# A change to a kernel

A Trainium2 kernel in raw Bass. Each change is traced through the code before it is run; then its result is given, and at the end why.

## The inputs

From the reference program:

~~~python
D_MODEL = 1024
BATCH = 1
SEQ = 256
DEPTH = 1
GRID_W = 64
NA_HEADS = 8
NA_HEAD_DIM = 64
NA_WIN_ROWS_MAX = 8
NA_WIN_COLS = 16
NA_WIDTH = NA_HEADS * NA_HEAD_DIM
MLA_HEADS = 8
MLA_Q_RANK = 256
MLA_KV_RANK = 128
MLA_NOPE_DIM = 64
MLA_ROPE_DIM = 32
MLA_V_DIM = 64
MLA_QK_DIM = MLA_NOPE_DIM + MLA_ROPE_DIM
MLA_WIDTH = MLA_HEADS * MLA_V_DIM
ROPE_THETA = 10000.0
ATTN_BLOCK = 128
IN_SPLITS = (NA_WIDTH, NA_WIDTH, NA_WIDTH, MLA_Q_RANK, MLA_KV_RANK, MLA_ROPE_DIM, D_MODEL, D_MODEL)
IN_COLS = 3 * NA_WIDTH + MLA_Q_RANK + MLA_KV_RANK + MLA_ROPE_DIM + 2 * D_MODEL
N_EXPERTS = 64
TOP_K = 8
N_GROUPS = 8
TOPK_GROUPS = 4
EXPERT_FF = 256
SHARED_FF = 256
ROUTED_SCALE = 2.5
MOE_CHUNK = 128
EPS = 1e-6
NEG_BIG = -1e30
DEPTH_2 = 2
CTX_LEN = 256
CHUNK = 128
A_HEADS = 4
A_HEAD_DIM = 128
A_W = A_HEADS * A_HEAD_DIM
B_GROUPS = 4
B_GROUP_DIM = 128
B_W = B_GROUPS * B_GROUP_DIM
AB_IN = 3 * A_W + 2 * B_W
AB_OUT = A_W + B_W
C_HEADS = 16
C_KV_HEADS = 4
C_HEAD_DIM = 64
def setup_inputs(seed=0):
    out = dict(first_inputs(seed))
    for name, value in second_inputs(seed + 1).items():
        if name != "x":
            out[name + "_2"] = value
    return out
def setup_inputs(seed=0):
    import zlib
    import numpy as np
    out = dict(_drawn_inputs(seed))
    spreads = {}
    factors = {'g_norm1': 8.0,
     'g_na_q': 8.0,
     'g_na_k': 8.0,
     'na_rpb': 8.0,
     'g_q_lat': 8.0,
     'w_uq': 3.748,
     'g_kv_lat': 8.0,
     'g_mla_q': 8.0,
     'g_mla_k': 8.0,
     'ctx_2': 4.189,
     'norm_g_2': 7.477,
     'ada_b_2': 3.0,
     'v_norm_g_2': 8.0,
     'spatial_b_2': 8.0,
     'sink_logit_2': 8.0,
     'final_g_2': 2.884}
    for name, (base, spread) in spreads.items():
        noise = np.random.default_rng([zlib.crc32(name.encode()), seed]).standard_normal(out[name].shape)
        drawn = base * np.exp(spread * noise) if base else spread * noise
        out[name] = __import__('jax').numpy.asarray(drawn.astype(out[name].dtype))
    for name, factor in factors.items():
        out[name] = (out[name] * factor).astype(out[name].dtype)
    return out
~~~

## The kernel

This version passes the check below. Parts that the changes do not touch are left out, as marked.

~~~python
from contextlib import ExitStack
import numpy as np
import concourse.bass as bass
from concourse import mybir
ALU = mybir.AluOpType
ACT = mybir.ActivationFunctionType
F32 = mybir.dt.float32
BF16 = mybir.dt.bfloat16
F32R = mybir.dt.float32r
I32 = mybir.dt.int32
U32 = mybir.dt.uint32
AXX = mybir.AxisListType.X
P = 128
D = 1024
KT = D // P
T = 256
TT = T // P
# ... lines 18 to 24 left out
SLAB = 2048
RING = 11
# ... lines 27 to 49 left out
    at, out = 0, []
# ... lines 51 to 54 left out
UNITS = units()
UNIT_OF = {r: m for m, (_, ranks_of) in enumerate(UNITS) for r in ranks_of}
LAST = len(UNITS) - 1
# ... lines 58 to 96 left out
    at, out = 0, {}
# ... lines 98 to 106 left out
def build(nc, x_d, ctx_d, consts_d, consts2_d, vecs_d, pos_d, rpb_d, spat_d, router_d, slabs_d, exp_d, out_d):
    with ExitStack() as ctx:
        def sb(name, shape, dt=F32):
            return ctx.enter_context(nc.sbuf_tensor(name, shape, dt))
        sems = {}
        def S(name):
            if name not in sems:
                sems[name] = ctx.enter_context(nc.semaphore(name))
            return sems[name]
        ring = sb("ring", [P, RING, SLAB])
# ... lines 117 to 125 left out
        mod1 = sb("mod1", [P, 48])
# ... lines 127 to 131 left out
        with nc.sbuf_tensor("halves", [P, 2, 2, 1024], F32R) as halves:
# ... lines 133 to 141 left out
        def cc(name, a=0, b=None):
            src, at = (cs, C_AT) if name in C_AT else (cs2, C2_AT)
            lo, hi = at[name]
            if src is cs2 and lo >= DFT_W:
                src, lo, hi = cs_late, lo - DFT_W, hi - DFT_W
            return src[:, lo + a:(hi if b is None else lo + b)]
# ... lines 148 to 176 left out
        acc = ar(7680, 2 * 1024, 2, 1024)
# ... lines 178 to 250 left out
        o2 = ar(6144, 2048, 8, 256)
# ... lines 252 to 255 left out
        with nc.sbuf_tensor("bias_room", [P, 8 * RUN + 1024], F32) as bias_room:
            braw = bias_room[:, 0:8 * RUN].rearrange("p (a b) -> p a b", a=8)
            bmask = bias_room[:, 8 * RUN:8 * RUN + 1024].rearrange("p (a b) -> p a b", a=2)
        with nc.sbuf_tensor("yhalf", [P, 2, 1024], F32R) as yhalf:
# ... lines 260 to 263 left out
        selT = sb("selT", [P, 2, P], F32R)
# ... lines 265 to 268 left out
        bank = [ctx.enter_context(nc.psum_tensor(f"bank{b}", [P, 512], F32)) for b in range(8)]
# ... lines 270 to 273 left out
        def full(eng, name):
            b, n = place[name]
            eng.wait_ge(psum_full[b], n + 1)
        def done(eng, name):
            b, n = place[name]
            eng.wait_ge(psum_done[b], n + 1)
        def bk(name):
            return bank[place[name][0]]
        def emptied(ins, name):
            ins.then_inc(psum_done[place[name][0]], 1)
# ... lines 284 to 286 left out
        def second_in(n):
            return S(f"second_in{slot_of[n]}")
        slabs = []
        slab_end = []
        first_end = {}
        slot_of = []
        room_of = []
# ... lines 294 to 296 left out
        def new_slab(src):
# ... lines 298 to 300 left out
            old = given[0].pop(0) if given else n - RING
# ... lines 302 to 353 left out
        def _(pe):
            mmul = nc.tensor.matmul
            def open_group(name, b):
                if uses[b]:
                    pe.wait_ge(psum_done[b], uses[b])
                place[name] = (b, uses[b])
                uses[b] += 1
                return bank[b]
            def close_group(ins, name):
                ins.then_inc(psum_full[place[name][0]], 1)
            def ask(src):
                return new_slab(src)
            def arrived(n):
                pe.wait_ge(slab_in[slot_of[n]], 16 * loads[n])
                return ring[:, slot_of[n], :]
            def take_slab(src):
                n = ask(src)
                return arrived(n), n
# ... lines 372 to 409 left out
            def rms_sums(name, b, n_tok, tiles=KT, src=None, squared=None):
                o = open_group(name, b)
                for k in range(tiles):
                    if squared:
                        pe.wait_ge(S(squared), k + 1)
                    mm = mmul(o[:, 0:n_tok], ones[:], hT[:, k, 0:n_tok] if src is None else src(k),
                              start=(k == 0), stop=(k == tiles - 1))
                close_group(mm, name)
            def two_sums(tag, name, b, side=0):
                o = open_group(name, b)
                lo, hi = T * side, T * side + T
                pe.wait_ge(S(tag + "_part"), KT - 2)
                mmul(o[:, 0:T], ones[:], hT[:, 0, lo:hi], start=True, stop=False)
                pe.wait_ge(S(tag), KT)
                close_group(mmul(o[:, 0:T], ones[:], hT[:, KT - 1, lo:hi], start=False, stop=True), name)
            def h_tile(name, k):
                pe.wait_ge(S(name), k + 1)
            def eight(n):
                return ring[:, slot_of[n], :].rearrange("p (k c) -> p k c", k=8)
# ... lines 429 to 461 left out
            def pair_of_heads(kind):
# ... lines 463 to 481 left out
                def turn(h):
                    pe.wait_ge(S(kind + "_probs"), h + 1)
                    for j in range(per):
                        name = (kind, "t", h, j)
                        o = open_group(name, 2 + h % 2 if per == 1 else (2, 3, 5)[(2 * h + j) % 3])
                        for kt in range(2):
                            for t in range(TT):
                                at = t * nk + (2 * j + kt) * P
                                mm = nc.tensor.transpose(o[:, 256 * kt + P * t:256 * kt + P * t + P],
                                                         probs(kind, h)[:, at:at + P], cc("ident"))
# ... lines 492 to 527 left out
                values(7)
                ada_fold(2)
            def last_attention(scores, turn, values):
# ... lines 531 to 536 stand in the diff
                        for t in range(4):
                            done(pe, ("v2", t))
                    if i >= 1:
# ... lines 540 to 542 left out
            rms_sums("sum1", 0, 256, squared="sq1")
            pe.wait_ge(S("silu_c"), 1)
            in_at = {}
            def first_inputs(slab, t, ks):
                name = (f"qk{slab}", t)
                if slab not in in_at:
                    in_at[slab] = take_slab(("in", slab))[1]
                o = open_group(name, 2 * slab + t) if ks[0] == 0 else bk(name)
                for k in ks:
                    h_tile("h1", k)
                    mm = mmul(o[:, 0:256], eight(in_at[slab])[:, k, t * P:(t + 1) * P], hT[:, k, 0:256], start=(k == 0), stop=(k == KT - 1))
                if ks[-1] == KT - 1:
# ... lines 555 to 557 left out
            def head_squares(j):
                pe.wait_ge(S("sq_qk"), j + 1)
                o = open_group(("qkn", j), 6 + j % 2)
                close_group(mmul(o[:, 0:256], cc("bones"), sqt[:, j % 2, 0:256], start=True, stop=True), ("qkn", j))
# ... lines 562 to 588 left out
            w, n = take_slab(("in", 3))
# ... lines 590 to 600 left out
            _, n = take_slab(("in", 4))
# ... lines 602 to 724 left out
            for half in range(2):
                wa, na = take_slab(("pna", half))
                wb, nb = take_slab(("pmla", half))
# ... lines 728 to 740 left out
                if half == 0:
                    two_sums("sq3c", "sum3c", 7, side=1)
            for s in range(4):
                w, n = take_slab(("out", s))
# ... lines 745 to 765 left out
            pe.wait_ge(S("sq2"), KT)
# ... lines 767 to 770 left out
            def turn_rows(g, b):
                o = open_group(("tk", g), b)
                for k in range(4):
                    mm = nc.tensor.transpose(o[:, P * k:P * k + P], rows[:, 4 * (g % 2) + k, (g // 2) * P:(g // 2) * P + P], cc("ident"))
                close_group(mm, ("tk", g))
            turn_rows(0, 1)
            done(pe, "rtT")
            o = open_group("rt", 7)
            for t in range(TT):
# ... lines 780 to 788 stand in the diff
            _, ng = take_slab(("shg", 0))
            shared_slab = dict(shg=ng)
            def shared(tag, t, b, ks):
                n = shared_slab[tag]
                o = open_group((tag, t), b) if ks[0] == 0 else bk((tag, t))
                for k in ks:
                    mm = mmul(o[:, 0:T + 1], eight(n)[:, k, t * P:(t + 1) * P], rows[:, k, :], start=(k == 0), stop=(k == KT - 1))
                if ks[-1] == KT - 1:
# ... lines 797 to 804 left out
            mmul(o[:, 0:64], cc("tri"), mask[:, 0, :], start=True, stop=True)
            mmul(o[:, 64:128], ones[:], mask[:, 0, :], start=True, stop=False)
            close_group(mmul(o[:, 64:128], cc("tri"), mask[:, 1, :], start=False, stop=True), "pos")
            shared("shg", 0, 0, range(0, 3))
            def turn_by_expert(name, src):
                o = open_group(name, 6)
                for t in range(TT):
                    mm = nc.tensor.transpose(o[0:64, P * t:P * t + P], src[:, t, :], cc("ident"))
# ... lines 813 to 821 left out
            mmul(o[0:1, 0:64], cc("expert")[0:64, :], perm, start=True, stop=True)
# ... lines 823 to 827 left out
            def gather(j, c):
# ... lines 829 to 835 left out
                n = P * min(2, LAST + 1 - 2 * j)
# ... lines 837 to 842 left out
            def gather_ahead(m, i):
                if 2 * (m // 2 + 1) <= LAST:
# ... lines 845 to 848 left out
            ends(ng, ("shg", 1))
            gather(0, 2)
            pe.wait_ge(S("gates_made"), 1)
# ... lines 852 to 868 stand in the diff
                        first_ones.extend(ask(("exp", r, i)) for i in range(3) for r in UNITS[0][1][i == 0:])
                        held["shu"] = ask(("shu", 0))
                        pe.wait_ge(S("early_in"), 16)
# ... lines 872 to 874 left out
                else:
                    got = [take_slab(("exp", r, j)) for r in UNITS[m][1]]
                return [w.rearrange("p (k c) -> p k c", c=512) for w, _ in got], [n for _, n in got if n is not None]
            def second_halves(ns):
                for n in ns:
                    if halved(slabs[n]):
                        before = sum(halved(slabs[i]) and slot_of[i] == slot_of[n] for i in range(n))
                        pe.wait_ge(second_in(n), 16 * before + 16)
            held, first_ones = {}, []
            def oabc(d, b):
                if d % 2 == 0:
                    held["oab"] = take_slab(("oab", d // 2))[1]
                n = held["oab"]
                o = open_group(("oabc", d), b)
                for j, k in enumerate((4, 5, 6, 7, 0, 1, 2, 3)):
# ... lines 890 to 894 left out
                    mm = mmul(o[:, 0:T], eight(n)[:, k, P * (d % 2):P * (d % 2) + P], y_c[:, k, :], start=(j == 0), stop=(j == KT - 1))
# ... lines 896 to 898 left out
            def channels(o, folds, n):
                mmul(o[:, 0:P], folds[:, n % 2, 0:P], cc("dft_c", 0, P), start=True, stop=True)
                mmul(o[:, P:2 * P], folds[:, n % 2, P:2 * P], cc("dft_c", P, 2 * P), start=True, stop=True)
                return mmul(o[0:1, P:2 * P], folds[:, n % 2, P:P + 1], cc("dft_c", 0, P), start=True, stop=True)
            def tokens(o, at):
                mmul(o[:, 0:T], at[:, 0:P], cc("dft_l", 0, T), start=True, stop=False)
                return mmul(o[:, 0:T], at[:, P:2 * P], cc("dft_l", T, 2 * T), start=False, stop=True)
            def shared_sums(m):
                w, n = take_slab(("shd", 0))
                pe.wait_ge(S("sh_act"), 2)
                for b in range(4):
                    for f in range(2):
                        mm = mmul(bank[b][:, :], shu[:, f, P * (b // 2):P * (b // 2) + P],
# ... lines 912 to 914 left out
            def context_step(m, kind, i, b):
# ... lines 916 to 921 left out
                if kind == "sum":
                    two_sums("sq4c", "sum4c", b, side=1)
# ... lines 924 to 938 left out
                if kind == "z":
# ... lines 940 to 943 left out
                    elif i % 2 == 0:
                        held[kind] = take_slab(("ab", 2 + i // 2))[1]
                    w = first_slab if i < 2 else idle_slab if i in (4, 5) else eight(held[kind])
# ... lines 947 to 951 left out
                elif kind == "v":
                    if i % 2 == 0:
                        held[kind] = take_slab(("ab", i // 2))[1]
                    for k in range(KT):
                        mm = mmul(o[:, 0:256], hT[:, k, T + P * (i % 2):T + P * (i % 2) + P], eight(held[kind])[:, k, :],
# ... lines 957 to 975 left out
            def unit(m):
                kind, ranks_of = UNITS[m]
                parts = slots_of(kind)
                o = open_group(("gu", m), 5)
                for half in range(2):
# ... lines 981 to 1006 left out
                    else:
                        close_group(mm, ("gu", m))
                        for n in ns:
# ... lines 1010 to 1016 stand in the diff
                if m == 0:
                    pe.wait_ge(S("ident_made"), 1)
                for f in range(2):
                    nc.tensor.transpose(o[:, P * f:P * f + P], hid[:, P * f:P * f + P], cc("ident"))
                for t in range(TT):
# ... lines 1022 to 1027 stand in the diff
                    o = open_group(("y", m, c), 6 + c)
                    if c:
                        for n in ns:
# ... lines 1031 to 1038 left out
            for m in range(LAST + 1):
                unit(m)
                if m == LAST - 2:
                    pe.wait_ge(S("listed"), 1)
                    more = pe.value_load(more_i[0:1, 0:1], min_val=0, max_val=MORE // UN)
            spare.extend(given[0][0:3 * UN])
            def more_tokens(m):
                def arrived(j, u):
                    pe.wait_ge(S("more_in"), 192 * m + 192)
                    return ring[:, slot_of[spare[UN * j + u]], :].rearrange("p (k c) -> p k c", c=512)
                pe.wait_ge(S("more_on_vector"), 7 * m + 1)
                for half in range(2):
                    if half:
                        pe.wait_ge(S("more_on_scalar"), 6 * m + 1)
                    for d in range(4 * half, 4 * half + 4):
                        for t in range(TT):
                            for q in range(2):
                                mm = mmul(bank[4][:, P * (d % 4):P * (d % 4) + P], halves[:, q, t, P * d:P * d + P],
                                          picked[:, t, 0:P], start=(t == 0 and q == 0), stop=(t == 1 and q == 1))
                    mm.then_inc(S("more_on_tensor"), 1)
                for t in range(TT):
                    for u in range(UN):
                        mm = mmul(bank[6][64 * u:64 * u + 64, 0:3], chosen[0][:, t, 64 * u:64 * u + 64], gnow[:, t, u, :], start=(t == 0), stop=(t == 1))
                mm.then_inc(S("more_on_tensor"), 1)
                pe.wait_ge(S("more_on_scalar"), 6 * m + 2)
                for half in range(2):
                    w = [arrived(half, u) for u in range(UN)]
                    for k in range(KT // 2):
                        kk = KT // 2 * half + k
                        for u in range(UN):
                            mm = mmul(bank[5][64 * u:64 * u + 64, :], xg_of(0, kk)[:, 64 * u:64 * u + 64], w[u][:, k, :], start=(kk == 0), stop=(kk == KT - 1))
                mm.then_inc(S("more_on_tensor"), 1)
                pe.wait_ge(S("more_on_vector"), 7 * m + 3)
                for f in range(2):
                    nc.tensor.transpose(bank[6][:, P * f:P * f + P], hid[:, P * f:P * f + P], cc("ident"))
                for t in range(TT):
                    mm = mmul(bank[6][:, 2 * P + P * t:3 * P + P * t], chosen[0][:, t, :], identb, start=True, stop=True)
# ... lines 1076 to 1078 left out
                for c in range(2):
                    for f in range(2):
                        for u in range(UN):
                            mm = mmul(bank[6 + c][64 * u:64 * u + 64, :], aT[:, f, 64 * u:64 * u + 64], w[u][:, 2 * c + f, :], start=(f == 0), stop=(f == 1))
                    mm.then_inc(S("more_on_tensor"), 1)
                pe.wait_ge(S("more_on_vector"), 7 * m + 7)
                for b in range(4):
                    for q in range(3):
                        mm = mmul(bank[b][:, :], selT_more[:, b // 2, :], yparts_more[:, q, 512 * (b % 2):512 * (b % 2) + 512], start=False, stop=False)
# ... lines 1088 to 1094 left out
            def context_keys(t, b, ks=range(KT)):
                if t == 0 and ks[0] == 0:
                    arrived(ck)
                o = open_group(("k2c", t), b) if ks[0] == 0 else bk(("k2c", t))
                for k in ks:
                    if t == 0:
                        h_tile("h4c", k)
# ... lines 1102 to 1118 stand in the diff
                tok_tiles(f"vab{s}", ("ab", s), 2, [6, 7], ready="h3" if s == 0 else None)
            def z_tile(i, n):
                o = open_group(("z", i), 3 + i % 2)
                for k in range(KT):
                    mm = mmul(o[:, 0:T], eight(n)[:, k, (i % 2) * P:(i % 2 + 1) * P], hT[:, k, 0:T], start=(k == 0), stop=(k == KT - 1))
# ... lines 1124 to 1132 left out
            def over_chunk(h):
                pe.wait_ge(S("v_norm"), 2)
                o = open_group(("sp", h), 1 + h % 2)
                for t in range(TT):
                    mm = mmul(o[:, P * t:P * t + P], vtok[:, t, P * h:P * h + P], spat[:, h, :], start=True, stop=True)
                close_group(mm, ("sp", h))
            for i in range(16):
                if i % 2 == 0:
                    _, n = take_slab(("ab", 2 + i // 2))
# ... lines 1142 to 1150 left out
            for d in range(KT):
                if d % 2 == 0:
                    _, n = take_slab(("oab", d // 2))
                o = open_group(("oabx", d), 3 + d % 2)
                for j, k in enumerate((4, 5, 6, 7, 0, 1, 2, 3)):
# ... lines 1156 to 1160 left out
                    mm = mmul(o[:, 0:T], eight(n)[:, k, P * (d % 2):P * (d % 2) + P], zT[:, k, 0:T], start=(j == 0), stop=(j == KT - 1))
# ... lines 1162 to 1164 left out
            _, cv = take_slab(("cin", 1))
            tok_tile(("v2", 2), cv, 2, 3)
            two_sums("sq4", "sum4", 5)
# ... lines 1168 to 1175 left out
                    pe.wait_ge(S("rope2"), 10)
                if s in (1, 2):
                    c_pairs[0](s - 1)
# ... lines 1179 to 1187 stand in the diff
                    name = ("rows", t, d // 4)
                    if d % 4 == 0:
                        open_group(name, 4 + 2 * t + d // 4)
# ... lines 1191 to 1204 stand in the diff
                        to_tokens(2 * s + t - 3)
                ends(n, ("oc", 2 * s + 1))
            pe.wait_ge(S("sq5_part"), KT - 2)
# ... lines 1208 to 1212 left out
                close_group(mmul(bk(("sum5", t))[:, 0:1], hT[:, KT - 1, P * t:P * t + P], ones[:, 0:1], start=False, stop=True), ("sum5", t))
            to_tokens(6)
            to_tokens(7)
# ... lines 1216 to 1222 stand in the diff
                if r not in expert_of:
                    if not expert_of:
                        full(sp, "sum2")
                        sp.dma_start(idle_slab, slabs_d[slabs_at["ab"] + 4].rearrange("p (k c) -> p k c", k=8)).then_inc(S("idle_in"), 16)
                        sp.wait_ge(S("ordered"), 1)
                    expert_of[r] = sp.value_load(order[0:1, r:r + 1], min_val=0, max_val=E - 1)
                return expert_of[r]
            def given_back(end):
                if end[0] in ("ada_read", "ada_side", "gu_half", "gu_quarter", "shared_summed"):
                    sp.wait_ge(S(end[0]), end[1])
                else:
                    full(sp, end)
            def load(n):
                slot, old = slot_of[n], room_of[n]
                src = slabs[n]
                room = ring[:, slot, :]
                if src[0] == "exp":
                    w = exp_d[expert(src[1]), src[2]]
                else:
                    w = slabs_d[slabs_at[src[0]] + src[1]]
                if halved(src):
# ... lines 1244 to 1252 stand in the diff
                    sp.dma_start(room, w).then_inc(slab_in[slot], 16)
                if old is not None and slab_end[old] == ("pm", 7) and not early:
                    early.append(n)
                    done(sp, ("na", "s", 7))
                    sp.dma_start(keys_room[:, :], exp_d[expert(UNITS[0][1][0]), 0]).then_inc(S("early_in"), 16)
                if old is not None and slab_end[old] == ("wo", 7):
                    done(sp, ("wo", 7))
                    sp.dma_start(first_slab, slabs_d[slabs_at["ab"] + 2].rearrange("p (k c) -> p k c", k=8)).then_inc(S("first_in"), 16)
            sp.dma_start(xT[:, 0, :, :], x_d).then_inc(S("x_in"), 16)
            for n in range(more0):
                load(n)
            sp.wait_ge(S("listed"), 1)
            more = sp.value_load(more_i[0:1, 0:1], min_val=0, max_val=MORE // UN)
            with sp.If(more > 0):
                for n in spare:
                    given_back(slab_end[n])
                with sp.Fori(0, more) as m:
                    sp.wait_ge(S("more_done"), m + 1)
                    for u in range(UN):
                        r = sp.value_load(ranks[0:1, bass.ds(UN * m + u, 1)], min_val=0, max_val=E)
                        e = sp.value_load(order[0:1, bass.ds(r, 1)], min_val=0, max_val=E - 1)
                        for j in range(3):
                            for h in range(2):
                                sp.dma_start(ring[:, slot_of[spare[UN * j + u]], 1024 * h:1024 * h + 1024], exp_d[e, j, :, 1024 * h:1024 * h + 1024]).then_inc(S("more_in"), 16)
            sp.wait_ge(S("more_done"), more + 1)
            for n in range(more0, len(slabs)):
                load(n)
            sp.wait_ge(S("left_out"), 1)
            sp.dma_start(out_d[0, :, 0:512], outs[:, 0, 0:512]).then_inc(S("stored_left"), 16)
            sp.wait_ge(S("right_out"), 1)
            sp.dma_start(out_d[0, :, 512:1024], outs[:, 0, 512:1024]).then_inc(S("stored_left"), 16)
            sp.wait_ge(S("left_out"), 2)
            sp.dma_start(out_d[1, :, 0:512], outs[:, 1, 0:512]).then_inc(S("stored_left"), 16)
            sp.wait_ge(S("stored_left"), 48)
        @block.gpsimd
        def _(pool):
# ... lines 1289 to 1298 left out
            for h in range(8):
# ... lines 1300 to 1309 left out
                for t in range(TT):
                    r = braw[:, h, :]
                    rev = bass.AP(r.tensor, r.offset + 62 * (1 - t) + 63, [list(r.ap[0]), [31, 4], [-1, 64]])
                    m = cc("namask")
# ... lines 1314 to 1335 left out
            pool.wait_ge(S("sq3"), 1)
# ... lines 1337 to 1339 left out
            for k in range(KT):
                g.tensor_scalar(gdiag[:, k, :], cc("ident"), vv("fg", k, k + 1), None, ALU.mult).then_inc(S("gain_diag"), 1)
            partial_sums("sq5")
        @block.scalar
        def _(act):
# ... lines 1345 to 1524 left out
            def gathered(j, c):
# ... lines 1526 to 1528 left out
                for i in range(2):
                    last = a.activation(to[:, i, 0:n], bk(("xg", j, c))[:, 256 * i:256 * i + n], ACT.Identity,
                                        bias=mod1[:, 24 + 2 * c + i:25 + 2 * c + i])
# ... lines 1532 to 1553 left out
            def unit(m):
# ... lines 1555 to 1560 left out
                if 2 * (m // 2 + 1) <= LAST:
                    gathered(m // 2 + 1, 2 * (m % 2))
                    gathered(m // 2 + 1, 2 * (m % 2) + 1)
                for c in range(2):
                    full(act, ("y", m, c))
                    a.copy(yhalf[:, 0, 512 * c:512 * c + 512], bk(("y", m, c))[:, :]).then_inc(S("y1_made"), 1)
# ... lines 1567 to 1569 left out
            def more_tokens(m):
                for half in range(2):
                    act.wait_ge(S("more_on_tensor"), 7 * m + (half + 1))
                    for d in range(4):
                        last = a.activation(xg3[:, half, d, 0:P], bank[4][:, P * d:P * d + P], ACT.Identity,
                                            bias=mod1[:, 24 + 4 * half + d:25 + 4 * half + d])
                    last.then_inc(S("more_on_scalar"), 1)
                act.wait_ge(S("more_on_tensor"), 7 * m + 4)
                a.activation(sgt, bank[5][:, 0:FF], ACT.Silu).then_inc(S("more_on_scalar"), 1)
                for c in range(2):
                    act.wait_ge(S("more_on_tensor"), 7 * m + (c + 6))
                    a.copy(yparts_more[:, 0, 512 * c:512 * c + 512], bank[6 + c][:, :]).then_inc(S("more_on_scalar"), 1)
# ... lines 1582 to 1586 left out
            for m in range(LAST + 1):
# ... lines 1588 to 1592 left out
                    more_tokens(m)
            for b in (1, 3):
                full(act, ("sums", b))
# ... lines 1596 to 1602 stand in the diff
                shift("h3", k, mod2[:, k, 0:1])
            for t in range(2):
                full(act, ("k2c", t))
# ... lines 1606 to 1656 left out
            for k in range(KT):
                done(act, ("oc", k))
# ... lines 1659 to 1671 left out
        def _(dve):
# ... lines 1673 to 1749 left out
            def weigh_slab(i):
                n = side_slabs[i]
                dve.wait_ge(slab_in[slot_of[n]], 16 * loads[n])
# ... lines 1753 to 1911 left out
            def residual(name, d, lo, hi, gate, src=None):
                at = xT[:, lo // T, d, lo % T:lo % T + hi - lo]
                return v.scalar_tensor_tensor(out=at, in0=bk(name)[:, 0:hi - lo] if src is None else src, scalar=gate,
                                              in1=at, op0=ALU.mult, op1=ALU.add)
            v.scalar_tensor_tensor(out=gs[:, :, 0], in0=mod1[:, 32:40], scalar=1.0, in1=vv("g2"), op0=ALU.add, op1=ALU.mult)
            link(v.tensor_copy(rows[:, :, T], mod1[:, 24:32]))
            for d in range(8):
                full(dve, ("wo", d))
                emptied(residual(("wo", d), d, 0, 256, mod1[:, 16 + d:17 + d]), ("wo", d))
# ... lines 1921 to 1933 left out
            def rest_of(g):
                dve.wait_ge(S("part_a"), 1 + (0, 2, 1, 3).index(g))
                at = halves[:, :, g // 2, 512 * (g % 2):512 * (g % 2) + 512]
                emptied(v.scalar_tensor_tensor(out=at[:, 1, :], in0=bk(("tk", g))[:, :], scalar=row_rms[:, g // 2:g // 2 + 1],
                                               in1=at[:, 0, :].bitcast(F32), op0=ALU.mult, op1=ALU.subtract), ("tk", g))
# ... lines 1939 to 1951 left out
            for t in range(TT):
                last = v.tensor_tensor(cmpb[:, t], cmpb[:, t], cc("gtri").rearrange("p (a b) -> p a b", a=8), ALU.mult)
# ... lines 1954 to 1965 left out
                last = v.match_replace(out=rep[:, t, :], in_to_replace=top[:, t, :], in_values=sel[:, t, :], imm_value=-3e38)
            link(last)
            v.tensor_tensor(mask, rep, sel, ALU.not_equal).then_inc(S("mask"), 1)
# ... lines 1969 to 1975 stand in the diff
            v.tensor_tensor(key_col, bk("counts")[0:64, 64:65], cc("by_col")[0:64, :], ALU.add)
            emptied(v.tensor_tensor(key_row, bk("counts")[0:64, 0:64], cc("by_row")[0:64, :], ALU.add), "counts")
            done(dve, "counts")
            link(v.tensor_scalar(beaten, key_row, key_col, None, ALU.is_gt))
            link(v.tensor_reduce(rank_col, beaten, AXX, ALU.add))
            v.tensor_scalar(perm, cc("iota", 0, 64)[0:64, :], rank_col, None, ALU.is_equal).then_inc(S("perm_made"), 1)
# ... lines 1982 to 1987 stand in the diff
                    for r, at, n_slots in ((ranks_of[0], 0, 96), (ranks_of[1], 96, 32)):
                        src = ranked[:, :, r:r + 1]
                        last = v.tensor_tensor(to[:, :, at:at + n_slots], bc(cc("iota"), [0, 2], [1, n_slots]),
                                               bc(src, [src.ap[1][0], 2], [0, n_slots]), ALU.is_equal)
                else:
# ... lines 1993 to 1995 left out
                    last = v.tensor_tensor(to.rearrange("p t (g w) -> p t g w", g=G), bc(cc("iota"), [0, 2], [0, G], [1, W]),
# ... lines 1997 to 2000 left out
            def pick(j):
                if j:
                    full(dve, ("xg", j - 1, 3))
                for m in range(2 * j, min(2 * j + 2, LAST + 1)):
# ... lines 2005 to 2011 left out
            rest_of(2)
# ... lines 2013 to 2016 left out
            rest_of(1)
            rest_of(3)
# ... lines 2019 to 2026 left out
            v.tensor_copy(identb, cc("ident")).then_inc(S("ident_made"), 1)
# ... lines 2028 to 2047 left out
            def context_residual(d):
                full(dve, ("oabc", d))
                emptied(residual(("oabc", d), d, T, 2 * T, mod2[:, 16 + d, 1:2]), ("oabc", d))
# ... lines 2051 to 2113 left out
            def unit(m):
# ... lines 2115 to 2134 left out
                for c in range(2):
                    dve.wait_ge(S("y1_made"), 2 * m + (c + 1))
                    last = v.tensor_tensor(yhalf[:, 1, 512 * c:512 * c + 512], bk(("y", m, c))[:, :],
                                           yhalf[:, 0, 512 * c:512 * c + 512].bitcast(F32), ALU.subtract)
# ... lines 2139 to 2146 left out
            def list_more(part):
                if part == 0:
                    for r in range(ROUNDS):
                        last = v.tensor_tensor(posx[:, :, E * r:E * r + E], ranked, bc(cc("caps", E * r, E * r + E), [0, 2], [1, E]), ALU.subtract)
                    link(last)
                    link(v.tensor_tensor(keys, bc(count_rank, [0, ROUNDS], [1, E]), cc("caps")[0:1, :].rearrange("p (a b) -> p a b", a=ROUNDS), ALU.is_gt))
                    link(v.tensor_tensor(keys, keys, cc("codes")[0:1, :], ALU.mult))
# ... lines 2154 to 2171 left out
            for m in range(LAST + 1):
                unit(m)
                list_more(m - 1)
            def more_tokens(m):
                dve.wait_ge(S("more_done"), m + 1)
                for u in range(UN):
                    code = dve.value_load(codes[0:1, bass.ds(UN * m + u, 1)], min_val=0, max_val=NONE)
                    for t in range(TT):
                        v.tensor_scalar(chosen[0][:, t, SLOTS * u:SLOTS * u + SLOTS], cc("iota", 0, SLOTS), posx[:, t, bass.ds(code, 1)], None, ALU.is_equal)
                        v.tensor_scalar(picked[:, t, SLOTS * u:SLOTS * u + SLOTS], cc("iota", 0, SLOTS), posx[:, t, bass.ds(code, 1)], None, ALU.is_equal)
# ... lines 2182 to 2185 left out
                v.tensor_reduce(gcol, bank[6][:, 0:3], AXX, ALU.add).then_inc(S("more_on_vector"), 1)
                dve.wait_ge(S("more_on_scalar"), 6 * m + 3)
                dve.wait_ge(S("more_on_vector"), 7 * m + 2)
                v.scalar_tensor_tensor(out=hid, in0=bank[5][:, FF:2 * FF], scalar=gcol, in1=sgt,
                                       op0=ALU.mult, op1=ALU.mult).then_inc(S("more_on_vector"), 1)
                dve.wait_ge(S("more_on_tensor"), 7 * m + 5)
                v.tensor_copy(aT[:, :, :].rearrange("p a b -> p (a b)"), bank[6][:, 0:2 * P])
                v.tensor_copy(selT_more[:, :, :].rearrange("p a b -> p (a b)"), bank[6][:, 2 * P:4 * P]).then_inc(S("more_on_vector"), 1)
                for c in range(2):
                    dve.wait_ge(S("more_on_scalar"), 6 * m + (c + 4))
                    v.tensor_tensor(yrest[:, 512 * c:512 * c + 512], bank[6 + c][:, :], yparts_more[:, 0, 512 * c:512 * c + 512],
# ... lines 2197 to 2201 left out
            with dve.If(more > 0):
                with dve.Fori(0, more) as m:
                    more_tokens(m)
# ... lines 2205 to 2218 stand in the diff
            invert("n3")
            for k in range(KT):
                scale("h3", k)
# ... lines 2222 to 2244 left out
            def spatial(h):
                full(dve, ("sp", h))
                t1 = smt[:, h % 2, 0:T]
                emptied(v.scalar_tensor_tensor(out=t1.rearrange("p (a b) -> p a b", a=2),
                                               in0=bk(("sp", h))[:, 0:T].rearrange("p (a b) -> p a b", a=2), scalar=vv("vg", h, h + 1),
                                               in1=bc(spat_bias[:, P * h:P * h + P], [0, 2], [1, P]), op0=ALU.mult, op1=ALU.add), ("sp", h))
                done(dve, ("sp", h))
# ... lines 2252 to 2260 left out
            for d in range(KT):
                full(dve, ("oabx", d))
                emptied(residual(("oabx", d), d, 0, T, mod2[:, 16 + d, 0:1]), ("oabx", d))
# ... lines 2264 to 2270 left out
            for j in range(10):
# ... lines 2272 to 2275 left out
                v.tensor_tensor(t2, src, cc("cos2"), ALU.mult)
                link(v.tensor_tensor(t1, t1, cc("sin2"), ALU.mult))
# ... lines 2278 to 2372 left out
def kernel(**inputs):
# ... lines 2374 to 2405 left out
    oc = x["w_out_c_2"][0].reshape(16, 64, 1024)[order].reshape(1024, 1024)
# ... lines 2407 to 2432 left out
~~~

## The check

Each version is built for the chip and then run in the instruction-level simulator with its race detector on. The run must end, and the outputs must be finite and agree with the reference within bounds. A version can fail by a data race, a semaphore race, a deadlock, NaN or inf, wrong values, a read of memory that it has not written, or a refusal by the build. The simulator fills memory that was never written with NaN and refuses most reads of bytes that still belong to an earlier tile. The race detector takes semaphore waits and drains, with what follows from them, as order. Queue order serves between TensorE's matmuls and transposes, except in the row-tile case below; on another engine it does not order a compute instruction's write after an earlier compute instruction's read, whatever the distance. It also counts as data races, when nothing orders them, two engines on one PSUM bank and 32-partition quadrant, reads included; two matmuls from different row tiles of one tiling mode into one bank and quadrant; and two Pool instructions in which different Q7 cores both read or both write the same 16 partitions, the cores being counted from each operand's start partition. A wait on an engine's compute instruction covers its earlier compute instructions. Most reads of SBUF or PSUM bytes last written under another tensor's name are refused, padding included.

## Change 1, to the kernel above

~~~diff
--- before.py
+++ after.py
@@ -531,6 +531,9 @@
                 for i in range(8):
                     if i < 6:
                         scores(i + 2)
+                    if i == 6:
+                        done(pe, ("c", "o", 3))
+                        first_output(range(0, 4))
                     turn(2 * i)
                     turn(2 * i + 1)
                     if i == 1:
@@ -780,9 +783,9 @@
                 mmul(o[:, 64 * t:64 * t + 64], rtS[:, t * P:(t + 1) * P], cc("fold64"), start=True, stop=True)
             shift_of = bass.AP(rtS.tensor, rtS.offset + T, [list(rtS.ap[0]), [0, P]])
             close_group(mmul(o[:, 128:192], shift_of, cc("fold64"), start=True, stop=True), "rt")
-            two_sums("sq2", "sum2", 7)
             turn_rows(2, 3)
             turn_rows(1, 2)
+            two_sums("sq2", "sum2", 7)
             turn_rows(3, 4)
             for f in LAST_FILL:
                 ada_slab(*f)
@@ -852,17 +855,21 @@
             turn_by_expert("gates_by_expert", gates)
             gather(0, 3)
             sort_by_rank("gates_by_rank", "gates_by_expert", 1, 6)
-            def scatter(m, last=False):
+            def scatter(m):
                 done(pe, ("y", m, 0))
                 done(pe, ("y", m, 1))
                 for b in range(4):
                     if m == 0:
                         open_group(("sums", b), b)
                     for q in range(2):
-                        mm = mmul(bank[b][:, :], selT[:, b // 2, :], yhalf[:, q, 512 * (b % 2):512 * (b % 2) + 512],
-                                  start=m == 0 and q == 0, stop=last and q == 1)
-                    if last:
-                        close_group(mm, ("sums", b))
+                        mmul(bank[b][:, :], selT[:, b // 2, :], yhalf[:, q, 512 * (b % 2):512 * (b % 2) + 512],
+                             start=m == 0 and q == 0, stop=False)
+            def last_scatter(c):
+                done(pe, ("y", LAST, c))
+                for b in (c, 2 + c):
+                    for q in range(2):
+                        mm = mmul(bank[b][:, :], selT[:, b // 2, :], yhalf[:, q, 512 * c:512 * c + 512], start=False, stop=q == 1)
+                    close_group(mm, ("sums", b))
             def expert_slabs(m, j):
                 if m == 0:
                     if j == 0:
@@ -1010,7 +1017,7 @@
                             ends(n, ("gu", m))
                     context_steps(m, half)
                 gather_ahead(m, 0)
-                if m:
+                if m and m < LAST:
                     scatter(m - 1)
                 o = open_group(("x", m), 6)
                 done(pe, ("gu", m))
@@ -1022,6 +1029,8 @@
                     mm = mmul(o[:, 2 * P + P * t:3 * P + P * t], chosen[m % 2][:, t, :], identb, start=True, stop=True)
                 close_group(mm, ("x", m))
                 gather_ahead(m, 1)
+                if m == LAST:
+                    scatter(m - 1)
                 done(pe, ("x", m))
                 w, ns = expert_slabs(m, 2)
                 for c in range(2):
@@ -1102,17 +1111,26 @@
                     mm = mmul(o[:, 0:T], eight(ck)[:, k, t * P:(t + 1) * P], hT[:, k, T:2 * T], start=(k == 0), stop=(k == KT - 1))
                 if ks[-1] == KT - 1:
                     close_group(mm, ("k2c", t))
-            context_keys(0, 4, range(0, 4))
-            scatter(LAST, last=True)
+            def turn_sums(j):
+                if j % 2 == 0:
+                    done(pe, ("sums", j // 2))
+                    done(pe, ("sums", 2 + j // 2))
+                o = open_group(("ac", j), (5, 6, 7, 0)[j])
+                for d in (2 * j, 2 * j + 1):
+                    for t in range(TT):
+                        at = T * (d % 2) + P * t
+                        mm = nc.tensor.transpose(o[:, at:at + P], acc[:, t, P * d:P * d + P], cc("ident"))
+                close_group(mm, ("ac", j))
+            last_scatter(0)
+            context_keys(0, 4, range(0, 2))
+            last_scatter(1)
+            turn_sums(0)
+            turn_sums(1)
+            context_keys(0, 4, range(2, 4))
+            turn_sums(2)
+            turn_sums(3)
+            rms_sums("sum3", 5, 256, squared="sq3")
             context_keys(0, 4, range(4, KT))
-            for g in (0, 2, 1, 3):
-                done(pe, ("sums", g))
-                o = open_group(("ac", g), (5, 6, 7, 0)[g])
-                for k in range(4):
-                    at = 512 * (g % 2) + P * k
-                    mm = nc.tensor.transpose(o[:, P * k:P * k + P], acc[:, g // 2, at:at + P], cc("ident"))
-                close_group(mm, ("ac", g))
-            rms_sums("sum3", 5, 256, squared="sq3")
             context_keys(1, 1)
             ends(ck, ("k2c", 1))
             for s in range(2):
@@ -1179,9 +1197,18 @@
             for t in range(2):
                 tok_tile(("v2", t), cv, t, 5 - t)
             ends(cv, ("v2", 1))
+            out_slab = []
+            def first_output(ks):
+                if ks[0] == 0:
+                    out_slab.extend(take_slab(("oc", 0)))
+                o = open_group(("oc", 0), 0) if ks[0] == 0 else bk(("oc", 0))
+                for k in ks:
+                    if k >= 4:
+                        done(pe, ("c", "o", k))
+                    mm = mmul(o[:, 0:256], eight(out_slab[1])[:, k, 0:P], o2[:, k, :], start=(k == 0), stop=(k == KT - 1))
+                if ks[-1] == KT - 1:
+                    close_group(mm, ("oc", 0))
             last_attention(*c_pairs)
-            done(pe, ("c", "o", 5))
-            pe.wait_ge(S("gain_diag"), KT)
             def to_tokens(d):
                 done(pe, ("oc", d))
                 for t in range(TT):
@@ -1191,14 +1218,14 @@
                     mm = mmul(bk(name)[:, P * (d % 4):P * (d % 4) + P], xT[:, 0, d, P * t:P * t + P], gdiag[:, d, :], start=True, stop=True)
                     if d % 4 == 3:
                         close_group(mm, name)
+            first_output(range(4, KT))
+            pe.wait_ge(S("gain_diag"), KT)
             for s in range(4):
-                w, n = take_slab(("oc", s))
+                w, n = take_slab(("oc", s)) if s else out_slab
                 w = w.rearrange("p (k c) -> p k c", k=8)
-                for t in range(2):
+                for t in range(s == 0, 2):
                     o = open_group(("oc", 2 * s + t), t)
                     for k in range(KT):
-                        if s == 0 and t == 0 and k >= 6:
-                            done(pe, ("c", "o", k))
                         mm = mmul(o[:, 0:256], w[:, k, t * P:(t + 1) * P], o2[:, k, :], start=(k == 0), stop=(k == KT - 1))
                     close_group(mm, ("oc", 2 * s + t))
                     if 2 * s + t >= 3:
@@ -1216,7 +1243,7 @@
         more0 = 1 + max(n for n, s in enumerate(slabs) if s[0] == "exp")
         @block.sync
         def _(sp):
-            expert_of, early = {}, []
+            expert_of, early, second = {}, [], []
             def expert(r):
                 if r >= E - UN:
                     return r - (E - UN)
@@ -1244,9 +1271,12 @@
                     if old is not None:
                         given_back(first_end.get(old, slab_end[old]))
                     sp.dma_start(room[:, 0:1024], w[:, 0:1024]).then_inc(slab_in[slot], 16)
-                    if old is not None:
-                        given_back(slab_end[old])
-                    sp.dma_start(room[:, 1024:2048], w[:, 1024:2048]).then_inc(second_in(n), 16)
+                    second.append((n, w))
+                    if len(second) == len(UNITS[LAST][1]):
+                        for i, at in second:
+                            if room_of[i] is not None:
+                                given_back(slab_end[room_of[i]])
+                            sp.dma_start(ring[:, slot_of[i], 1024:2048], at[:, 1024:2048]).then_inc(second_in(i), 16)
                 else:
                     if old is not None:
                         given_back(slab_end[old])
@@ -1596,7 +1626,7 @@
                 emptied(a.copy(acc[:, b // 2, 512 * (b % 2):512 * (b % 2) + 512], bank[b][:, :]), ("sums", b))
             load_table(ACT.Sqrt)
             for k in range(KT):
-                done(act, ("ac", 2 + k // 4))
+                done(act, ("ac", k // 2))
                 square("sq3", k)
             root(1, rstd, "n3", T)
             for k in range(KT):
@@ -1969,7 +1999,6 @@
             dve.wait_ge(S("mask"), 1)
             link(v.memset(order[0:1, E:E + 1], 0))
             v.tensor_tensor(gates, lg, mask, ALU.mult)
-            rest_of(0)
             mean("n2", "sum2", at=1)
             full(dve, "counts")
             v.tensor_copy(count_col, bk("counts")[0:64, 64:65])
@@ -1982,6 +2011,7 @@
             full(dve, "pos")
             emptied(v.scalar_tensor_tensor(out=pos1, in0=bk("pos")[:, 0:128].rearrange("p (a b) -> p a b", a=2), scalar=1.0,
                                            in1=mask, op0=ALU.add, op1=ALU.mult), "pos")
+            rest_of(0)
             def select(m, to):
                 kind, ranks_of = UNITS[m]
                 if kind == "X":
@@ -2205,14 +2235,13 @@
             for b in (0, 2):
                 full(dve, ("sums", b))
                 emptied(v.tensor_copy(acc[:, b // 2, 512 * (b % 2):512 * (b % 2) + 512], bank[b][:, :]), ("sums", b))
-            for g in (0, 2, 1, 3):
-                t, hf = g // 2, g % 2
-                full(dve, ("ac", g))
-                for k in range(4):
-                    d = 4 * hf + k
-                    last = residual(None, d, P * t, P * t + P, mod1[:, 40 + d:41 + d], src=bk(("ac", g))[:, P * k:P * k + P])
-                emptied(last, ("ac", g))
-            done(dve, ("ac", 1))
+            for j in range(4):
+                full(dve, ("ac", j))
+                for i in range(2):
+                    d = 2 * j + i
+                    last = residual(None, d, 0, T, mod1[:, 40 + d:41 + d], src=bk(("ac", j))[:, T * i:T * i + T])
+                emptied(last, ("ac", j))
+            done(dve, ("ac", 2))
             done(dve, ("ac", 3))
             gains(0, 0)
             mean("n3", "sum3")
~~~

### Trace

1. The hunks, in order.
 - `last_attention`: at `i == 6`, `done(pe, ("c","o",3))` and `first_output(range(0,4))`; bank 0, slab ("oc",0), `o2`.
 - `two_sums("sq2","sum2",7)` moves after `turn_rows(1,2)`; bank 7.
 - `scatter` loses `last`; new `last_scatter(c)` closes "sums" on banks c and 2+c; `selT`, `yhalf`.
 - `unit`: for `m == LAST`, `scatter(m-1)` moves from before group ("x", m) to after its close and `gather_ahead(m, 1)`.
 - Tail: `turn_sums(j)` replaces the loop over g; banks 5, 6, 7, 0; context keys re-split; "sum3" earlier.
 - Output: `first_output` defined; ("oc",0) leaves the s/t loop.
 - Sync: second halves collected in `second` and loaded together.
 - Scalar: `done(act, ("ac", k // 2))`.
 - Vector: `rest_of(0)` moves after "pos"; the residual loop follows the new "ac" groups.

2. `first_output` at i = 6. It is defined before `last_attention(*c_pairs)` is called, so the name resolves. `out_slab.extend(take_slab(...))` gives [w, n], and `eight(out_slab[1])` uses n. Does bank 0 still hold scores? `scores(i + 2)` ends with `scores(7)` at i = 5, so no score group is opened later, and `open_group` waits for all earlier uses of bank 0. The banks of scores and values are in left-out lines. The printed turns use 2, 3 and 5. Could the wait at i = 6 need a later turn? By then turns 0 to 11 are issued, and heads 12 to 15 are the outstanding ones. The loop already keeps two pairs ahead, so the wait asks for no more distance than `scores(i + 2)` did; the probability buffers' depth is not printed.

3. The rest of ("oc",0). `first_output(range(4, KT))` does `done(pe, ("c","o",k))` for k = 4 to 7, then closes the group. `range(s == 0, 2)` is range(1, 2) for s = 0 and range(0, 2) otherwise. ("oc",1) reads all of `o2` after those four waits. ("oc",2) reopens bank 0 through `open_group`. The removed wait on o 5 is covered by the wait for k = 5. Whether the wait on o 3 covers o 0 to 2 depends on the engine that empties them, in left-out lines.

4. `two_sums("sq2", ...)`. Bank 7's order stays "rt", then "sum2". Banks 3 and 2 are opened by `turn_rows` in the same order as before. No name is used before placement.

5. `rest_of(0)` frees bank 1 later, now after `full(dve, "pos")`. Could TensorE need bank 1 before "pos" is closed? The printed groups up to "pos" use banks 7, 3, 2, 4 and, after it, 0 for ("shg",0). The banks of "counts" and "pos" are left out, so nothing printed closes a cycle. The wait on `part_a` for g = 0 is 1, still the lowest of the four.

6. Sync second halves. `second` grows by one per halved slab, and the loads go out when its length equals `len(UNITS[LAST][1])`. Which slabs are halved is left out. If they are one per rank of the last unit, the block fires once on the last of them. Each load keeps its `given_back(slab_end[...])` and `second_in(i)`. Nothing printed shows a second batch.

7. The tail. `last_scatter(0)` touches banks 0 and 2, columns 0 to 511; `last_scatter(1)` touches banks 1 and 3. `turn_sums(0)` and `(1)` wait for sums 0 and 2 and read acc columns 0 to 511 (d = 0 to 3); `(2)` and `(3)` wait for sums 1 and 3 and read d = 4 to 7. A transpose lands at T*(d%2) + P*t, columns 0, 128, 256, 384 of one bank. The vector loop reads `T * i : T * i + T` with d = 2j + i, so tile and tokens match. Scalar waits for ("ac", k // 2), the group holding tile k. "sum3" reopens bank 5 after ("ac",0) is emptied. This part agrees.

8. The moved `scatter(LAST - 1)`. `selT = sb("selT", [P, 2, P], F32R)` has one copy: its middle index is the token tile, `selT[:, b // 2, :]`. Both `scatter(LAST - 1)` and `last_scatter` read the same bytes, once with the selection of LAST-1 and once with that of LAST. The new selection must be written between those reads. Its source is the group ("x", m): `mmul(o[:, 2 * P + P * t:3 * P + P * t], chosen[m % 2][:, t, :], identb, ...)` into bank 6, columns 256 to 511.

9. What ordered the rewrite before? TensorE issued `scatter(m - 1)`, then ("x", m), then `close_group(mm, ("x", m))`. The copy out of bank 6 needs psum_full[6], and that increment came after the scatter's reads. A wait on an engine's compute instruction covers its earlier compute instructions, so read then write was ordered.

10. What orders it now, for m = LAST? The queue runs: transposes of `hid`, selection matmuls, `close_group(("x", LAST))`, `gather_ahead(LAST, 1)`, `scatter(LAST - 1)`, `done(pe, ("x", LAST))`, then the y groups. `gather_ahead` is guarded by `2 * (m // 2 + 1) <= LAST`, which is false at m = LAST: for LAST even it asks LAST + 2, for LAST odd LAST + 1. The increment of psum_full[6] therefore precedes the eight scatter matmuls, which may still be running.

11. Could a left-out wait before the copy into `selT` save it? The copy's own lines are left out; the matching printed pair in `more_tokens` copies the two halves of bank 6 to `aT` and `selT_more` on VectorE. Any such wait would need a TensorE increment issued after the scatter. The matmuls in `scatter` carry no `then_inc`. The next TensorE signal is the close of ("y", LAST, 0), whose group opens on bank 6 (`6 + c`) only after ("x", LAST) is emptied. Bank 6 must be read out before that, the selection columns included. A copy held back for a y signal would itself deadlock with `done(pe, ("x", LAST))`. A staging buffer between bank 6 and `selT` would be the only escape, and no printed line suggests one.

12. Does engine order help? The Trainium skill's architecture page says that engines run in parallel and are ordered only by semaphores, so the VectorE write and TensorE read are free against each other. Would waits through y(LAST-1) order it? They order the earlier unit's evacuation before the scatter, the wrong direction: the need is scatter's read before the selection write of LAST.

13. `yhalf` in the same move. Its rewrite for LAST follows `full(act, ("y", LAST, c))`, whose close comes after the scatter in TensorE's order. That side closes.

14. Weighing. Steps 2, 5 and 6 leave only unseen lines. Steps 8 to 12 give an unordered read and write of `selT` at the last unit on every schedule; late matmuls could also take the last unit's selection with the previous unit's outputs. The forecast is a data race on `selT`, between `scatter(LAST - 1)` and the copy of ("x", LAST).

Verdict before the run: it fails with a data race (chance of passing: 8 in 100).

### Result

The version failed with a data race.

~~~text
RaceCondition: Single-core race (core 0)
WRITE(selT) without proper synchronization with prior op READ(selT) which is PE instruction #2862, but this WRITE is only synchronized with PE instructions through #2858.
Prior Instruction I-3938 :  PE Matmult out=[dt.float32@bank1_set:[[512, 128], [1, 512]]] in=[dt.float32r@yhalf_set+1536:[[2048, 128], [1, 512]], dt.float32r@selT_set:[[256, 128], [1, 128]]] start_tensor_calc=False stop_tensor_calc=False tile_size=(128, 128) tile_position=(0, 0) 
Current Instruction I-9917 : DVE TensorCopy out=[dt.float32r@selT_set:[[256, 128], [1, 256]]] in=[dt.float32@bank6_set+256:[[512, 128], [1, 256]]]  update:S[psum_done6]++1
~~~

## Trying a fix

Steps 8 to 12 found this. PE #2862 is the `scatter(LAST - 1)` read for bank 1, q 1 (yhalf offset 1536). The DVE copy from bank 6, column 256, I-9917, is ordered only through PE #2858, four matmuls earlier, the close of ("x", LAST).

~~~diff
--- before.py
+++ after.py
@@ -1018,5 +1018,5 @@
                     context_steps(m, half)
                 gather_ahead(m, 0)
-                if m and m < LAST:
+                if m:
                     scatter(m - 1)
                 o = open_group(("x", m), 6)
@@ -1030,6 +1030,4 @@
                 close_group(mm, ("x", m))
                 gather_ahead(m, 1)
-                if m == LAST:
-                    scatter(m - 1)
                 done(pe, ("x", m))
                 w, ns = expert_slabs(m, 2)
~~~

Every scatter of an earlier unit again precedes the close of ("x", m), whose wait then covers its `selT` reads. No buffer, bank use or semaphore count is added, and the split last scatter stays. Faults may still be hidden behind the first one: the batched second halves, bank 0 for `first_output` and the later `rest_of(0)` rest partly on left-out lines. Nothing printed there closes a cycle, so a pass is likely. Chance of passing: 86 in 100.

The patched version passed the check.

The run confirms that restoring the order cures the fault: the race is gone and none showed behind it; the patched version was not run on a chip. It gives up one part of the change, the last unit's later `scatter(m - 1)`. That #2858 is the close of ("x", LAST) is a likely count, since the message does not name it. The change's other hunks passed only together, so none is proven alone. No other printed place shows the same slip.

## Why change 1 failed

The rule that decides is the check's own: a wait on an engine's compute instruction covers that engine's earlier compute instructions, and nothing later. Before the change `if m:` put each `scatter(m - 1)` ahead of group ("x", m), so the wait on that close covered the reads of the single `selT`.

A chip would be exposed as well (not run): the Trainium skill's architecture page calls unsynced concurrent access to the same memory a real hazard, and late scatter matmuls could take the last unit's selection.

The trace in hindsight. Steps 8 to 11 decided it and hold: one `selT`, the x close issued before the eight scatter matmuls, and no later TensorE signal that could hold the copy back without deadlock. The result settles step 11's doubt about a staging buffer: the copy goes from bank 6 straight into `selT`, on the Vector engine as inferred. Steps 2, 3, 5 and 6 rested on left-out lines (score banks, which engine empties the `o` groups, the banks of "counts" and "pos", which slabs are halved). They named no second fault, and the patched version, which passed, keeps those changes.

To carry over. When a matmul block is moved past the group close that releases another engine's rewrite of its single-buffered operand, check that some TensorE signal, on the block's last matmul, on a later compute instruction or on a later drain, still gates that rewrite.
